# A change to a kernel

A Trainium2 kernel in raw Bass. Each change is traced through the code before it is run; then its result is given, and at the end why.

## The inputs

From the reference program:

~~~python
D_MODEL = 1024
BATCH = 1
SEQ = 256
DEPTH = 1
N_META = 16
BLOCK_Q = 128
EPS = 1e-6
MLA_HEADS = 8
MLA_Q_RANK = 256
MLA_KV_RANK = 256
MLA_NOPE_DIM = 64
MLA_ROPE_DIM = 32
MLA_V_DIM = 64
MLA_QK_DIM = MLA_NOPE_DIM + MLA_ROPE_DIM
ROPE_THETA = 10000.0
DIFF_HEADS = 4
DIFF_HEAD_DIM = 64
DIFF_V_DIM = 2 * DIFF_HEAD_DIM
DIFF_QK_WIDTH = DIFF_HEADS * 2 * DIFF_HEAD_DIM
DIFF_V_WIDTH = DIFF_HEADS * DIFF_V_DIM
NUM_BUCKETS = 32
MAX_DISTANCE = 128
_S1 = MLA_Q_RANK
_S2 = _S1 + MLA_KV_RANK
_S3 = _S2 + MLA_ROPE_DIM
_S4 = _S3 + DIFF_QK_WIDTH
_S5 = _S4 + DIFF_QK_WIDTH
IN_WIDTH = _S5 + DIFF_V_WIDTH
IN_SPLITS = (_S1, _S2, _S3, _S4, _S5)
MIX_WIDTH = MLA_HEADS * MLA_V_DIM + DIFF_V_WIDTH
PEER_HEADS = 8
PEER_N_KEYS = 128
PEER_N_EXPERTS = PEER_N_KEYS * PEER_N_KEYS
PEER_TOPK = 16
PEER_QUERY_DIM = 256
PEER_SUBKEY_DIM = PEER_QUERY_DIM // 2
PEER_CHUNK = 128
N_ATTN_HEADS = 8
HEAD_DIM = 64
ATTN_WIDTH = N_ATTN_HEADS * HEAD_DIM
N_CONV_GROUPS = 8
CONV_GROUP_DIM = 64
def setup_inputs(seed=0):
    out = dict(first_inputs(seed))
    for name, value in second_inputs(seed + 1).items():
        if name != "x":
            out[name + "_2"] = value
    return out
def setup_inputs(seed=0):
    import zlib
    import numpy as np
    out = dict(_drawn_inputs(seed))
    spreads = {}
    factors = {'mla_q_norm': 6.59,
     'mla_kv_norm': 6.169,
     'mla_qk_norm_q': 6.63,
     'mla_qk_norm_k': 6.446,
     'diff_q_norm': 2.882,
     'diff_k_norm': 3.148,
     'diff_subln': 7.587,
     'b_ada_2': 2.935,
     'norm1_g_2': 8.0,
     'norm2_g_2': 8.0,
     'b_merge_2': 22.513,
     'norm3_g_2': 64.0,
     'final_g_2': 7.941,
     'ffn_norm': 3.338,
     'w_attn_out_2': 3.8}
    for name, (base, spread) in spreads.items():
        noise = np.random.default_rng([zlib.crc32(name.encode()), seed]).standard_normal(out[name].shape)
        drawn = base * np.exp(spread * noise) if base else spread * noise
        out[name] = __import__('jax').numpy.asarray(drawn.astype(out[name].dtype))
    for name, factor in factors.items():
        out[name] = (out[name] * factor).astype(out[name].dtype)
    return out
~~~

## The kernel

This version passes the check below. Parts that the changes do not touch are left out, as marked.

~~~python
import math
from contextlib import ExitStack
import numpy as np
import concourse.bass as bass
from concourse import mybir
F32 = mybir.dt.float32
F32R = mybir.dt.float32r
U32 = mybir.dt.uint32
ACT = mybir.ActivationFunctionType
ALU = mybir.AluOpType
AX = mybir.AxisListType.X
P = 128
D = 1024
KD = D // P
SEQ, META = 256, 16
KEYS = META + SEQ
ROWS = (P, P, META)
COL0 = (META, META + P, 0)
QT = 2
EPS = 1e-6
NEG = -1e30
MH, MQR, MKVR, NOPE, ROPE, MV = 8, 256, 256, 64, 32, 64
QK = NOPE + ROPE
HALF = ROPE // 2
DH, DD = 4, 64
DV = 2 * DD
LAMBDA_INIT = 0.8 - 0.6 * math.exp(0.0)
BUCKETS, MAX_DIST = 32, 128
C_C, C_ROPE = 0, MQR + MKVR
C_DQ = C_ROPE + ROPE
C_DK = C_DQ + DH * 2 * DD
C_DV = C_DK + DH * 2 * DD
IN_W = C_DV + DH * DV
PH, NK, TOPK, PQ = 8, 128, 16, 256
SLOTS = PH * TOPK
FF = 2816
FT = FF // P
SH, SD = 8, 64
CW = 512
ADA_W = 256
class Signal:
    def __init__(self, sem):
        self.sem, self.sent = sem, 0
    def mark(self, ins):
        self.sent += 1
        ins.then_inc(self.sem, 1)
    def step(self, eng, ins):
        self.mark(ins)
        eng.wait_ge(self.sem, self.sent)
def bucket_one_hot():
    dist = KEYS - 1 - np.arange(KEYS + SEQ)
    n = np.maximum(dist, 0)
    exact = BUCKETS // 2
    large = exact + (np.log(np.maximum(n, 1).astype(np.float32) / np.float32(exact))
                     / np.float32(math.log(MAX_DIST / exact)) * np.float32(BUCKETS - exact)).astype(np.int32)
    bucket = np.where(n < exact, n, np.minimum(large, BUCKETS - 1))
    return ((bucket[None] == np.arange(BUCKETS)[:, None]) & (dist >= 0)[None]).astype(np.float32)
def rope_table():
    inv = np.float32(10000.0) ** (-np.arange(HALF, dtype=np.float32) / np.float32(HALF))
    ang = np.arange(KEYS, dtype=np.float32)[:, None] * inv[None]
    return np.concatenate([np.cos(ang), np.sin(ang)], 1).astype(np.float32)
def spread(ap, *shape):
    while len(ap.shape) < len(shape):
        ap = ap.unsqueeze(len(ap.shape))
    return ap.to_broadcast(list(shape))
def program(nc, t, out):
    ctx = ExitStack()
    with ctx:
        def sb(name, cols, dt=F32, rows=P):
            return ctx.enter_context(nc.sbuf_tensor(name, [rows, cols], dt))
        def sem(name):
            return ctx.enter_context(nc.semaphore(name))
        def signal(name):
            return Signal(sem(name))
        RING, SLOT = 6, 2048
        hx = sb("hx", QT * D)[:].rearrange("p (t d) -> p t d", t=QT)
# ... lines 77 to 83 left out
        stats = sb("stats", 128)[:]
# ... lines 85 to 91 left out
        small = sb("small", 256)[:]
        def area(tensor, at, cols):
            assert at + cols <= tensor.shape[1]
            return tensor[:, at:at + cols]
# ... lines 96 to 127 left out
        NM = 4
# ... lines 129 to 143 left out
        def table(n, dt=F32, cols=SLOTS):
            at = B0 + 7168 + P * n if n < 15 else C0 + 512 + P * (n - 15) if n < 19 else WR + P * (n - 19)
            tab = area(arena, at, cols)
            return tab if dt == F32 else tab.bitcast(dt)
# ... lines 148 to 155 left out
        GB = 8
# ... lines 157 to 164 left out
        CHUNK = KD // 2 * ADA_W
        ada_chunk = [[(area(ring, Y0 + 1536 + QT * D + KD * SEQ + i * CHUNK, CHUNK) if s == 0 else late[:, 3 * D + i * CHUNK:3 * D + (i + 1) * CHUNK])
                      .rearrange("p (k n) -> p k n", k=KD // 2) for i in range(2)] for s in range(3)]
        uT = area(arena, 0, KD * SEQ).rearrange("p (k n) -> p k n", k=KD)
        nrm = area(arena, 2048, QT * D).rearrange("p (t d) -> p t d", t=QT)
        silu = area(arena, 4096, 2 * SEQ).rearrange("p (b n) -> p b n", b=2)
        hT = area(arena, 4608, 4 * SEQ).rearrange("p (b n) -> p b n", b=4)
        part = area(arena, 5632, D)
        g_final = area(arena, 6656, D)
        at = [7680]
        def mix(cols, *dims):
            piece = area(arena, at[0], cols)
            at[0] += cols
            return piece.rearrange("p (a n) -> p a n", a=dims[0]) if dims else piece
        PAD = SEQ + 2
# ... lines 180 to 182 left out
        ZW = SEQ + P
        zx, zlog, zsp = (mix(4 * ZW, 4) for _ in range(3))
        assert at[0] <= B0
        def rounded(name, base, col, cols):
            return nc.alloc_sbuf_tensor_at(name, [P, cols], F32R, offset=base + 4 * col)[:]
        HI_AT = (7680, 9728, 11776, 13824, 17928, 19976)
# ... lines 189 to 192 left out
        u_lo = rounded("u_lo", arena_at, 0, KD * SEQ).rearrange("p (k n) -> p k n", k=KD)
        u_hi = rounded("u_hi", arena_at, 2048, KD * SEQ).rearrange("p (k n) -> p k n", k=KD)
# ... lines 195 to 199 left out
        psum = [ctx.enter_context(nc.psum_tensor(f"bank{i}", [P, 512], F32)) for i in range(8)]
        LB = 4
# ... lines 202 to 204 left out
        fill_dram = nc.dram_tensor("bias_by_distance", [4, KEYS + SEQ], F32, kind="Internal")
        SKEW = P * (KEYS + SEQ + 1)
        skew_dram = nc.dram_tensor("bias_by_distance_skewed", [DH, SKEW], F32, kind="Internal")
# ... lines 208 to 224 left out
        sums, roots = signal("sums"), signal("roots")
        dve, act = signal("dve"), signal("act")
        gains_ready, fill_ready = signal("gains_ready"), signal("fill_ready")
        xn_ready, c_row_ready = signal("xn_ready"), signal("c_row_ready")
        m_ready, p_ready = signal("m_ready"), signal("p_ready")
        a_ready, y_ready = signal("a_ready"), signal("y_ready")
        dk_ready, dq_ready = signal("dk_ready"), signal("dq_ready")
        head_ready = signal("head_ready")
        lam_sums, lam_exps = signal("lam_sums"), signal("lam_exps")
        stored = sem("stored")
        ld_wq = [sem(f"ld_wq{i}") for i in range(4)]
        ld_keys, ld_gffn = sem("ld_keys"), sem("ld_gffn")
        hn_ready, c_ready = signal("hn_ready"), signal("c_ready")
        ld_ada, ld_ada_bias = [sem(f"ld_ada{i}") for i in range(2)], sem("ld_ada_bias")
        gps, gps_go = signal("gps"), sem("gps_go")
        ada_ready, ada_full, ada_free, mod_ready = (signal(n) for n in ("ada_ready", "ada_full", "ada_free", "mod_ready"))
        hi_ready, lo_ready = signal("hi_ready"), signal("lo_ready")
        mix_hi_ready, mix_lo_ready, conv_in = signal("mix_hi_ready"), signal("mix_lo_ready"), signal("conv_in")
        u_hi_ready, u_split, h_order = signal("u_hi_ready"), signal("u_split"), signal("h_order")
        bests, softs, routed = signal("bests"), signal("softs"), signal("routed")
        rows_ld = [sem(f"rows_ld{i}") for i in range(GB)]
        rows_free = sem("rows_free")
        expert8_ready = signal("expert8_ready")
        n_ready = signal("n_ready")
        u_even, u_odd = signal("u_even"), signal("u_odd")
        flipped = signal("flipped")
        b_sums, b_roots = signal("b_sums"), signal("b_roots")
        w_ld = [sem(f"w_ld{i}") for i in range(RING)]
        gu_full, silu_ready, h_ready, down_done = (signal(n) for n in ("gu_full", "silu_ready", "h_ready", "down_done"))
        ffn_out = signal("ffn_out")
        x_full, x_act, x_dve = signal("x_full"), signal("x_act"), signal("x_dve")
        z_full, z_free, e_ready, sp_ready, prob_ready = (signal(n) for n in ("z_full", "z_free", "e_ready", "sp_ready", "prob_ready"))
        masked = signal("masked")
        log_ready, min_ready, conv_ready, merged_ready = (signal(n) for n in ("log_ready", "min_ready", "conv_ready", "merged_ready"))
        ld_final, out_ready = sem("ld_final"), signal("out_ready")
        dots_ready, acts_ready = signal("dots_ready"), signal("acts_ready")
        STEPS = [(tt, g) for tt in range(QT) for g in range(4)]
        def maps(g):
            return range(4) if g < 2 else range(0, 4, 2)
# ... lines 264 to 273 left out
        for tt in range(3):
            a_jobs += [("q", tt, n) for n in range(2) if tt < QT] + [("kv", tt, n) for n in range(2)]
        a_jobs += [("dv", tt) for tt in range(3)] + [("dkT", tt) for tt in range(3)] + [("dqT", tt) for tt in range(QT)]
        for tt in range(3):
            a_jobs += [("qT", tt, n) for n in range(2) if tt < QT] + [("kT", tt, n) for n in range(2)]
        for i, (tt, g) in enumerate(STEPS):
            a_jobs += [("pT", i, m) for m in maps(g)]
        d_jobs += [("hnT", tt, b) for tt in range(QT) for b in range(2)]
        ADA_JOBS = ("columns", 0, 1)
        a_jobs += [("ada", job) for job in ADA_JOBS]
        a_jobs += [("keysT", n) for n in range(4)]
        QUARTERS = ((0, 1, 2, 3), (3, 2, 1, 0))
        q_jobs = []
        for tt in range(QT):
# ... lines 288 to 292 left out
        def bank_of(job, at, lane):
            return lane[at[job] % LB]
        def open_bank(pe, job, at, lane, free):
            if at[job] >= LB:
                pe.wait_ge(free.sem, at[job] - LB + 1)
            return bank_of(job, at, lane)
        def full_bank(eng, job, at, lane, full):
            eng.wait_ge(full.sem, at[job] + 1)
            return bank_of(job, at, lane)
# ... lines 302 to 310 left out
        ROWS_OF = {("x", 2): META, ("c", 2): META, ("dk", 2): META, ("k", 2): META}
        BLOCKS = FT // 2
        MIX = [("in", n) for n in range(20)] + [("conv", n) for n in range(2)] + [("attn", n) for n in range(2)] + [("out", n) for n in range(4)]
        FIRST = (0, 3 * BLOCKS + len(MIX))
        MIX0 = 3 * BLOCKS
        MIX_COLS = [256 * n for n in (*range(6, 12), *range(0, 6), *range(12, 20))]
# ... lines 317 to 322 left out
        def ffn_slot(f, parity, c):
            return (FIRST[f] + 3 * parity + c) % RING
        def landed(f, i, parity, c):
            return i * 16 + 16 * ((FIRST[f] + 3 * parity + c) // RING + 1)
        def split_count(f, b, c):
            base = f * 3 * BLOCKS
            if isinstance(b, int) and (b == 0 and c < 2 or b == BLOCKS - 1 and c == 2):
                return base + (c + 1 if c < 2 else 3 * BLOCKS)
            return b * 3 + (base + (0, 1, 5)[c])
        IN = 20
        def mix_slot(n):
            return (MIX0 + n) % RING
        def mix_hi_of(n):
            if n < 14:
                return mix_hi[("sga", "sgb")[n % 2]]
            return mix_hi[{14: "conv", 15: "sgb"}.get(n, ("conv", "qk")[n % 2])]
        def each_block(eng, tile, split):
            def both(i, parity, last=False):
                b = i * 2 + parity
                tile(b * 2, 2 * parity)
                if not last:
                    for c in range(2):
                        split(i + 1 if parity else i, 1 - parity, c)
                tile(b * 2 + 1, 2 * parity + 1)
                split(i, parity, 2)
# ... lines 348 to 355 left out
        def _(sp):
# ... lines 357 to 404 left out
            def ffn_loads(f):
                w_gu = t[f"ffn{f + 1}_w_gu_2"][0].rearrange("(k p) n -> p k n", p=P)
                w_down = t[f"ffn{f + 1}_w_down_2"][0].rearrange("(j p) n -> p j n", p=P)
                def block_loads(b, parity, waits):
                    for c in range(3):
                        slot = (FIRST[f] + 3 * parity + c) % RING
                        waits(b, parity, c)
                        dst = w_slots[slot].rearrange("p (k n) -> p k n", k=KD if c < 2 else 2)
                        src = w_gu[:, :, bass.ds(b * 256 + c * FF, 256)] if c < 2 else w_down[:, bass.ds(b * 2, 2), :]
                        sp.dma_start(dst, src).then_inc(w_ld[slot], 16)
                def first(b, parity, c):
                    n = 3 * b + c
                    if f == 0 and n < 2:
                        sp.wait_ge(d_full.sem, d_at["yT", QT - 1, 1] + 1)
                    elif f == 0 and n < 4:
                        sp.wait_ge(hn_ready.sem, QT)
                    elif f == 0:
                        sp.wait_ge(routed.sem, QT)
                    else:
                        mix_slot_used(len(MIX) - RING + n)
                def steady(b, parity, c):
                    if c < 2:
                        sp.wait_ge(gu_full.sem, b * 2 + (f * FT - 2))
                    else:
                        sp.wait_ge(down_done.sem, b * 2 + (f * FT - 2))
# ... lines 430 to 435 left out
            def mix_slot_used(n):
                kind, m = MIX[n]
                job = {"in": ("in", m), "conv": ("ya", 2 * m + 1), "attn": ("yb", 2 * m + 1), "out": ("wo", m)}[kind]
                sp.wait_ge(x_full.sem, x_at[job] + 1)
# ... lines 440 to 454 left out
            for tt in range(QT):
                sp.wait_ge(out_ready.sem, tt + 1)
                sp.dma_start(out[0, tt * P:(tt + 1) * P], nrm[:, tt]).then_inc(stored, 16)
            sp.wait_ge(stored, 16 * QT)
        @block.gpsimd
        def _(pool):
# ... lines 461 to 483 left out
            ADA_OPS = 4
            CHUNKS = D // ADA_W
            def load_ada(s, m, i, half):
                ks = slice(half * KD // 2, (half + 1) * KD // 2)
                gp.dma_start(ada_chunk[s][half], w_ada[:, ks, bass.ds(i * ADA_W + (3 * s + m) * D, ADA_W)]).then_inc(ld_ada[half], 16)
            def sum_ada(s, m, i, half):
                pool.wait_ge(ld_ada[half], i * 16 + ((3 * s + m) * CHUNKS * 16 + 16))
                c = ada_chunk[s][half]
                dst = ada_sum[s][m][:, bass.ds(i * ADA_W, ADA_W)]
                ops = [(c, c, spread(c_act[:, half * KD // 2:(half + 1) * KD // 2], P, KD // 2, ADA_W), ALU.mult)]
                ops += [(c[:, 0:w], c[:, 0:w], c[:, w:2 * w], ALU.add) for w in (2, 1)]
                ops += [(dst, dst, c[:, 0], ALU.add)]
                for n, (o, x, y_, op) in enumerate(ops):
                    if n == ADA_OPS - 1:
                        pool.sem_inc(gps_go, 1)
                    gp.tensor_tensor(o, x, y_, op).then_inc(gps.sem, 1)
                    pool.wait_ge(gps.sem, i * (2 * ADA_OPS) + (gps.sent + half * ADA_OPS + n + 1))
# ... lines 501 to 521 left out
            def final_scale(s):
                if s == 0:
                    pool.wait_ge(a_free.sem, a_at["ada", "columns"] + 1)
                else:
                    pool.wait_ge(ada_free.sem, len(ADA_JOBS) * (s - 1) + 1)
                g = GAIN[f"norm{s + 1}_g_2"]
                gps.step(pool, gp.tensor_scalar(mod[:, s, 1], mod[:, s, 1], 1.0, None, ALU.add))
                mod_ready.mark(gp.tensor_tensor(mod[:, s, 1], mod[:, s, 1], gains[:, g:g + KD], ALU.mult))
# ... lines 530 to 533 left out
            for phase, (src, tt) in enumerate((("peer_u", 0), ("peer_u", 1), ("peer_v", 0), ("peer_v", 1))):
# ... lines 535 to 537 left out
                with gp.Fori(0, SLOTS // (2 * GB)) as i:
                    for half in range(2):
                        first = (i * 2 + (phase * (SLOTS // GB) + half)) * GB
                        pool.wait_ge(rows_free, first + 1)
                        idx = expert8[:, half * GB:(half + 1) * GB]
                        gp.tensor_copy(idx, expert[tt][:, bass.ds((i * 2 + half) * GB, GB)]).then_inc(expert8_ready.sem, 1)
                        pool.wait_ge(expert8_ready.sem, i * 2 + (phase * (SLOTS // GB) + half + 1))
                        for j in range(GB):
                            pool.wait_ge(rows_free, first + (j + 1))
                            pool.wait_ge(routed.sem, tt + 1)
                            gp.indirect_dma_start(out=rows[:, j], out_offset=None, in_=weights,
# ... lines 549 to 554 left out
        def _(sc_e):
            ac = nc.scalar
            def root(name, rows=P):
                k, cols, width = norm_at[name]
                sc_e.wait_ge(sums.sem, k + 1)
                roots.mark(ac.activation(rstd[0:rows, cols], stats[0:rows, cols], ACT.Sqrt, bias=eps[0:rows], scale=1.0 / width))
            def evac(job, pairs, scale=1.0):
                bank = full_bank(sc_e, job, a_at, lane_a, a_full)
                for dst, src in pairs(bank):
                    last = ac.activation(dst, src, ACT.Copy, scale=scale)
                a_free.mark(last)
            ac.dma_start(w_slot[0], t["w_in"][0].rearrange("(k p) n -> p k n", p=P)[:, :, C_C:C_C + 512]).then_inc(ld_c, 16)
            sc_e.wait_ge(consts.sem, 9)
            for tt in range(3):
                root(("x", tt), ROWS[tt])
            sc_e.wait_ge(gains_ready.sem, 1)
            c_ready.mark(ac.activation(c_act, gains[:, GAIN["c_2"]:GAIN["c_2"] + KD], ACT.Silu))
            for tt in range(3):
# ... lines 573 to 589 left out
                    def kv(b):
                        b = b[0:ROWS[tt], :].rearrange("p (h c) -> p h c", h=4)
                        k4 = k_row[0:ROWS[tt], tt].rearrange("p (h c) -> p h c", h=MH)[:, 4 * n:4 * n + 4, 0:NOPE]
                        v4 = v_row[0:ROWS[tt], tt].rearrange("p (h c) -> p h c", h=MH)[:, 4 * n:4 * n + 4]
                        return [(k4, b[:, :, 0:NOPE]), (v4, b[:, :, NOPE:])]
# ... lines 595 to 608 left out
            for tt in range(3):
# ... lines 610 to 615 left out
                for n in range(2):
                    evac(("kT", tt, n), lambda b: [(kT[0:QK, 4 * n:4 * n + 4, COL0[tt]:COL0[tt] + r],
                                                    b[0:QK, 0:4 * r].rearrange("p (h n) -> p h n", h=4))],
                         scale=gains[0:QK, GAIN["mla_qk_norm_k"]:GAIN["mla_qk_norm_k"] + 1])
            sc_e.wait_ge(lam_sums.sem, 1)
            lam_exps.mark(ac.activation(lam[:, 2:4], lam[:, 0:2], ACT.Exp))
            for i in range(len(STEPS) + 1):
                if i < len(STEPS):
                    tt, g = STEPS[i]
                    nk = META + P * (tt + 1)
                    sc_e.wait_ge(m_ready.sem, i + 1)
                    if i >= 2:
                        sc_e.wait_ge(a_full.sem, a_at["pT", i - 2, maps(STEPS[i - 2][1])[-1]] + 1)
                    for m in range(4):
                        last = ac.activation(pb[i % 2][:, m, 0:nk], sc[i % 2][:, m, 0:nk], ACT.Exp,
# ... lines 631 to 633 left out
                if i:
                    tt, g = STEPS[i - 1]
                    if i >= 2:
                        sc_e.wait_ge(d_full.sem, d_at["o", i - 2] + 1)
                    for m in maps(g):
                        s = m
# ... lines 640 to 642 left out
            for job in ADA_JOBS:
                if job == "columns":
                    evac(("ada", job), lambda b: [(mod[:, 0, 0:2], b[:, 0:2 * KD].rearrange("p (m k) -> p m k", m=2))])
                else:
                    evac(("ada", job), lambda b: [(gates[0][:, job * 512:(job + 1) * 512], b[:, :])], scale=0.5)
            root("h1")
            for n in range(4):
                evac(("keysT", n), lambda b: [(keysT[:, 4 * n:4 * n + 4], b[:, :].rearrange("p (s n) -> p s n", s=4))])
            for job in q_jobs:
                what, tt, n = job
                dst = pqT[:, 4 * n:4 * n + 4, P * tt:P * tt + P] if what == "pq" else ps[tt][:, 4 * n:4 * n + 4]
                evac(job, lambda b: [(dst, b[:, :].rearrange("p (s n) -> p s n", s=4))])
            def soft(tt):
                sc_e.wait_ge(bests.sem, tt + 1)
                softs.mark(ac.activation(gate[tt], gate[tt], ACT.Exp))
            for tt in range(QT):
                soft(tt)
            for tt in range(QT):
                sc_e.wait_ge(dots_ready.sem, tt + 1)
                acts_ready.mark(ac.activation(dots[tt], dots[tt], ACT.Gelu))
            def round_slot(f):
                def split(i, parity, c):
                    slot = ffn_slot(f, parity, c)
                    sc_e.wait_ge(w_ld[slot], landed(f, i, parity, c))
                    ac.activation(w_hi[slot], w_slots[slot], ACT.Copy).then_inc(hi_ready.sem, 1)
                return split
            for c in range(2):
                round_slot(0)(0, 0, c)
            def norm_part(s):
                b = slice(2 * s, 2 * s + 2)
                sc_e.wait_ge(b_sums.sem, s + 1)
                b_roots.mark(ac.activation(rstd[:, b], stats[:, b], ACT.Sqrt, bias=eps, scale=1.0 / D))
                if s == 3:
                    return
                sc_e.wait_ge(mod_ready.sem, s + 1)
                for j in (1, 3):
                    sc_e.wait_ge(flipped.sem, 4 * s + j + 1)
                    for k in (2 * j, 2 * j + 1):
                        u_odd.mark(ac.activation(uT[:, k], psum[j][:, (k % 2) * SEQ:(k % 2 + 1) * SEQ], ACT.Identity,
                                                 scale=mod[:, s, 1, k:k + 1], bias=mod[:, s, 0, k:k + 1]))
                sc_e.wait_ge(u_odd.sem, u_odd.sent)
                for j in (1, 3):
                    last = ac.activation(u_hi[:, 2 * j:2 * j + 2], uT[:, 2 * j:2 * j + 2], ACT.Copy)
                u_hi_ready.mark(last)
            def silu_part(f):
                def tile(j, c):
                    sc_e.wait_ge(gu_full.sem, j + (f * FT + 1))
                    if f or not isinstance(j, int) or j >= 2:
                        sc_e.wait_ge(h_ready.sem, j + (f * FT - 1))
                    ac.activation(silu[:, c % 2], psum[c][:, 0:SEQ], ACT.Silu).then_inc(silu_ready.sem, 1)
                each_block(ac, tile, round_slot(f))
            def ada_out(s):
                for n, job in enumerate(ADA_JOBS):
                    sc_e.wait_ge(ada_full.sem, len(ADA_JOBS) * (s - 1) + n + 1)
                    if job == "columns":
                        ada_free.mark(ac.activation(mod[:, s, 0:2], psum[n][:, 0:2 * KD].rearrange("p (m k) -> p m k", m=2), ACT.Copy))
                    else:
                        ada_free.mark(ac.activation(gates[s][:, job * 512:(job + 1) * 512], psum[n][:, :], ACT.Copy, scale=(0.5, 1.0, 0.5)[s]))
            norm_part(0)
            silu_part(0)
            def round_mix(n):
                slot = mix_slot(n)
                sc_e.wait_ge(w_ld[slot], 16 * ((MIX0 + n) // RING + 1))
                if n == 14:
                    sc_e.wait_ge(conv_in.sem, 1)
                mix_hi_ready.mark(ac.activation(mix_hi_of(n), w_slots[slot], ACT.Copy))
            for n in range(2):
# ... lines 710 to 712 left out
            def x_out(n):
                sc_e.wait_ge(x_full.sem, n + 1)
                if n + 2 < IN:
                    round_mix(n + 2)
# ... lines 717 to 731 left out
            def soft_part(r):
                sc_e.wait_ge(min_ready.sem, r + 1)
                act.step(sc_e, ac.activation(zx, zx, ACT.Exp))
                e_ready.mark(ac.activation(zx, zx, ACT.Ln, bias=1.0))
            def prob_part(r):
                sc_e.wait_ge(log_ready.sem, r + 1)
                prob_ready.mark(ac.activation(zx, zlog, ACT.Exp))
            for n in range(6):
# ... lines 740 to 750 left out
            for n in range(14, IN):
                x_out(n)
            sc_e.wait_ge(x_full.sem, x_at["wo", 0] + 1)
            for c in range(2):
                round_slot(1)(0, 0, c)
# ... lines 756 to 760 left out
        def _(pe):
            te = nc.tensor
            def d_bank(job):
                return open_bank(pe, job, d_at, lane_d, d_free)
            def a_bank(job):
                return open_bank(pe, job, a_at, lane_a, a_free)
            def flip(bank, at, src, rows, cols):
                return te.transpose(bank[0:cols, at:at + rows], src, ident[0:rows, 0:rows])
# ... lines 769 to 780 left out
            def chunk(name, rhs, width, tiles):
                for tt in tiles:
                    bank = a_bank((name, tt))
                    pe.wait_ge(d_free.sem, d_at["nT", tt, 1] + 1)
                    for k in range(KD):
                        last = te.matmul(bank[0:ROWS[tt], 0:width], nT[:, k, COL0[tt]:COL0[tt] + ROWS[tt]], rhs[:, k],
                                         start=(k == 0), stop=(k == KD - 1))
                    a_full.mark(last)
# ... lines 789 to 893 left out
            def over_partitions(bank, s, job):
                if job == "columns":
                    for col in range(2 * KD):
                        m, k = divmod(col, KD)
                        last = te.matmul(bank[:, col:col + 1], ada_sum[s][m][:, k * P:(k + 1) * P], ones[:, 0:1], start=True, stop=True)
                    return last
                return te.matmul(bank[:, :], ones, ada_sum[s][2][:, job * 512:(job + 1) * 512], start=True, stop=True)
# ... lines 901 to 944 left out
                                             hnT[:, k, P * tt:P * tt + P], start=(k == 0), stop=(k == KD - 1))
                    else:
                        last = te.matmul(bank[:, j * NK:(j + 1) * NK], pqT[:, 4 * n + j, P * tt:P * tt + P], keysT[:, 4 * n + j], start=True, stop=True)
                a_full.mark(last)
            def transposed_norm(s):
                for j in range(4):
                    for tt in range(QT):
                        if j == 0:
                            pe.wait_ge(n_ready.sem, QT * s + tt + 1)
                    for a in range(2):
                        for tt in range(QT):
                            last = flip(psum[j], a * SEQ + tt * P, nrm[:, tt, (2 * j + a) * P:(2 * j + a + 1) * P], P, P)
                    flipped.mark(last)
                pe.wait_ge(u_even.sem, 4 * (s + 1))
                pe.wait_ge(u_odd.sem, 4 * (s + 1))
                pe.wait_ge(u_split.sem, s + 1)
            THREE = ((0, 0), (0, 1), (1, 0))
            def ffn(f):
                def up(j, c, i):
                    if f or not isinstance(j, int) or j >= 4:
                        pe.wait_ge(h_ready.sem, j + (f * FT - 3))
                    parity = c // 2
                    for w in range(2):
                        if c % 2 == 0:
                            pe.wait_ge(lo_ready.sem, split_count(f, i * 2 + parity, w))
                        slot = ffn_slot(f, parity, w)
                        weight = [x.rearrange("p (k n) -> p k n", k=KD) for x in (w_hi[slot], w_lo[slot])]
                        for k in range(KD):
                            for n, (a, b) in enumerate(THREE):
                                last = te.matmul(psum[c][:, w * SEQ:(w + 1) * SEQ], weight[a][:, k, (c % 2) * P:(c % 2 + 1) * P], (u_hi, u_lo)[b][:, k],
                                                 start=(k == 0 and n == 0), stop=(k == KD - 1 and n == 2), skip_group_check=True)
                    last.then_inc(gu_full.sem, 1)
                def down(j, c, i, first=False, final=False):
                    pe.wait_ge(h_ready.sem, j + (f * FT + 1))
                    parity = c // 2
                    if c % 2 == 0:
                        pe.wait_ge(lo_ready.sem, split_count(f, i * 2 + parity, 2))
                    slot = ffn_slot(f, parity, 2)
                    weight = [x.rearrange("p (j n) -> p j n", j=2) for x in (w_hi[slot], w_lo[slot])]
                    for tt in range(QT):
                        for m, (a, b) in enumerate(THREE):
                            for n in range(2):
                                last = te.matmul(psum[4 + 2 * tt + n][:, :], (h_hi, h_lo)[a][:, c, tt * P:(tt + 1) * P],
                                                 weight[b][:, c % 2, n * 512:(n + 1) * 512],
                                                 start=first and m == 0, stop=final and m == 2, skip_group_check=True)
                    last.then_inc(down_done.sem, 1)
                for j in range(4):
                    up(j, j, 0)
                    if j >= 2:
                        down(j - 2, j - 2, 0, first=(j == 2))
                with te.Fori(1, 5) as i:
                    for c in range(4):
                        up(i * 4 + c, c, i)
                        if c >= 2:
                            down(i * 4 + (c - 2), c - 2, i)
                        else:
                            down(i * 4 + (c - 2), c + 2, i - 1)
                for j in (20, 21):
                    up(j, j % 4, 5)
                    down(j - 2, (j - 2) % 4, 4)
                down(20, 0, 5)
                down(21, 1, 5, final=True)
            def modulation(s):
                pe.wait_ge(ada_ready.sem, s + 1)
                for n, job in enumerate(ADA_JOBS):
                    ada_full.mark(over_partitions(psum[n], s, job))
                pe.wait_ge(ada_free.sem, len(ADA_JOBS) * s)
# ... lines 1012 to 1016 left out
            def x_bank(job):
                n = x_at[job]
                if 4 <= n < 24:
                    pe.wait_ge(x_act.sem, n - 3)
                elif n >= 24:
                    pe.wait_ge(x_dve.sem, n - 23)
                return psum[4 + n % 4]
            def z_bank(job):
                n = z_at[job]
                if n >= 4:
                    pe.wait_ge(z_free.sem, n - 3)
                return psum[n % 4]
            def weight(n, width):
                slot = (MIX0 + n) % RING
                pe.wait_ge(w_ld[slot], 16 * ((MIX0 + n) // RING + 1))
                return w_slots[slot].rearrange("p (k n) -> p k n", k=2048 // width)
            def project(n):
                pe.wait_ge(mix_lo_ready.sem, n + 1)
                w = [x.rearrange("p (k n) -> p k n", k=KD) for x in (mix_hi_of(n), w_lo[mix_slot(n)])]
                u = (u_hi, u_lo)
                bank = x_bank(("in", n))
                for a in range(2):
                    cols = slice(a * P, (a + 1) * P)
                    for k in range(KD):
                        for m, (i, j) in enumerate(THREE):
                            start, stop = k == 0 and m == 0, k == KD - 1 and m == 2
                            if 4 <= n < 6:
                                last = te.matmul(bank[:, a * 256:(a + 1) * 256], u[i][:, k, cols], w[j][:, k], start=start, stop=stop)
                            else:
                                last = te.matmul(bank[:, a * SEQ:(a + 1) * SEQ], w[i][:, k, cols], u[j][:, k], start=start, stop=stop)
                x_full.mark(last)
            def z_maps(r):
                for h in range(4):
                    bank = z_bank(("z", r, h))
                    pair, c = (4 * r + h) // 2, SD * (h % 2)
                    rows_ = slice(c, c + SD)
                    te.matmul(bank[:, 0:SEQ], skT[rows_, pair, 0:P], sqT[rows_, pair], start=True, stop=True)
                    z_full.mark(te.matmul(bank[:, SEQ:ZW], skT[rows_, pair, P:], sqT[rows_, pair, P:], start=True, stop=True))
            def remainders(r):
                pe.wait_ge(sp_ready.sem, r + 1)
                for h in range(4):
                    bank = z_bank(("rem", r, h))
                    te.matmul(bank[:, 0:SEQ], later, zsp[:, h, 0:SEQ], start=True, stop=False, skip_group_check=True)
                    te.matmul(bank[:, P:SEQ], ones, zsp[:, h, SEQ:ZW], start=False, stop=True, skip_group_check=True)
                    z_full.mark(te.matmul(bank[:, SEQ:ZW], later, zsp[:, h, SEQ:ZW], start=True, stop=True, skip_group_check=True))
            def attend(r):
                pe.wait_ge(masked.sem, r + 1)
                bank = z_bank(("o", r))
                for h in range(4):
                    c, at_ = SD * (h % 2), SEQ * (h // 2)
                    vc = slice((4 * r + h) * SD, (4 * r + h + 1) * SD)
                    te.matmul(bank[c:c + SD, at_:at_ + SEQ], sv_row[:, 0, vc], zx[:, h, 0:SEQ], start=True, stop=False, skip_group_check=True)
                    last = te.matmul(bank[c:c + SD, at_ + P:at_ + SEQ], sv_row[:, 1, vc], zx[:, h, SEQ:ZW], start=False, stop=True, skip_group_check=True)
                z_full.mark(last)
# ... lines 1071 to 1113 left out
        def _(ve):
            v = nc.vector
            def take(job):
                return full_bank(ve, job, d_at, lane_d, d_full)
            def step(ins):
                dve.step(ve, ins)
            def sum_squares(name, src, rows=P):
                k, cols, width = norm_at[name]
                n = cols.stop - cols.start
                sq = tmp[0:rows, 0:n * width].rearrange("p (g w) -> p g w", g=n)
                step(v.tensor_tensor(sq, src, src, ALU.mult))
                assert sums.sent == k
                sums.step(ve, v.tensor_reduce(stats[0:rows, cols], sq, AX, ALU.add))
            def invert(name, rows=P):
                k, cols, width = norm_at[name]
                ve.wait_ge(roots.sem, k + 1)
                step(v.reciprocal(rstd[0:rows, cols], rstd[0:rows, cols]))
                return rstd[0:rows, cols]
# ... lines 1132 to 1184 left out
            def half_heads(name, tt, c, ready):
                r = ROWS[tt]
                src = pr[0:r, tt, c:c + 512].rearrange("p (g w) -> p g w", w=DD)
                if ready is None:
                    sum_squares((name, tt), src, r)
                else:
                    ready.mark(v.tensor_tensor(src, src, spread(invert((name, tt), r), r, 8, DD), ALU.mult))
# ... lines 1192 to 1202 left out
            def heads(which, tt):
                row = (q_row if which == "q" else k_row)[0:ROWS[tt], tt]
                return row.rearrange("p (h c) -> p h c", h=MH)
# ... lines 1206 to 1321 left out
            def per_head(tab):
                return tab.rearrange("p (h k) -> p h k", h=PH)
            def top_keys(tt, part):
                segs = range(4 * part, 4 * part + 4)
                ve.wait_ge(a_free.sem, a_at["ps", tt, part] + 1)
                top16([ps[tt][:, s] for s in segs], [top_v[:, s] for s in segs], [top_i[:, s] for s in segs])
            def top_pairs(tt, part):
                pair = top_v.rearrange("p (h s) k -> p h s k", s=2)
                cand = wide[0]
                if part == 0:
                    step(v.tensor_copy(top_f, top_i))
                    step(v.tensor_tensor(cand, spread(pair[:, :, 0], P, PH, TOPK, TOPK),
                                         pair[:, :, 1].unsqueeze(2).to_broadcast([P, PH, TOPK, TOPK]), ALU.add))
                heads = range(4 * part, 4 * part + 4)
                top16([cand[:, h].rearrange("p a b -> p (a b)") for h in heads], [per_head(best)[:, h] for h in heads],
                      [per_head(flat)[:, h] for h in heads])
                if part == 1:
                    bests.mark(v.tensor_tensor(per_head(gate[tt]), per_head(best), spread(per_head(best)[:, :, 0], P, PH, TOPK), ALU.subtract))
            def pick(tt, half):
                idx_pair = top_f.rearrange("p (h s) k -> p h s k", s=2)
                op, arg, dst = ((ALU.logical_shift_right, 4, e_hi), (ALU.bitwise_and, TOPK - 1, e_lo))[half]
                step(v.tensor_scalar(half_i, flat, arg, None, op))
                step(v.tensor_copy(half_f, half_i))
                step(v.tensor_tensor(wide[1], spread(per_head(half_f), P, PH, TOPK, TOPK),
                                     iota16[:, 0:TOPK].unsqueeze(1).unsqueeze(1).to_broadcast([P, PH, TOPK, TOPK]), ALU.is_equal))
                step(v.tensor_tensor(wide[1], wide[1], idx_pair[:, :, half].unsqueeze(2).to_broadcast([P, PH, TOPK, TOPK]), ALU.mult))
                step(v.tensor_reduce(per_head(dst), wide[1], AX, ALU.add))
                if half == 1:
                    step(v.scalar_tensor_tensor(out=e_hi, in0=e_hi, scalar=float(NK), in1=e_lo, op0=ALU.mult, op1=ALU.add))
                    routed.step(ve, v.tensor_copy(expert[tt], e_hi))
            def normalize(tt):
                ve.wait_ge(softs.sem, tt + 1)
                z = slot8[:, 16:16 + PH]
                step(v.tensor_reduce(z, per_head(gate[tt]), AX, ALU.add))
                step(v.reciprocal(z, z))
                step(v.tensor_tensor(per_head(gate[tt]), per_head(gate[tt]), spread(z, P, PH, TOPK), ALU.mult))
            def dot_groups(tt, first, count):
                base = dve.sent
                with v.Fori(0, count) as i:
                    at = i + (tt * GROUPS + first)
                    for j in range(GB):
# ... lines 1363 to 1365 left out
                        v.tensor_tensor_reduce(out=prod[:, j % 2], in0=rows[:, j], in1=hn[:, tt], scale=1.0, scalar=0.0, op0=ALU.mult,
                                               op1=ALU.add, accum_out=slot8[:, j:j + 1]).then_inc(rows_free, 1)
                    ve.wait_ge(rows_free, at * GB + 2 * GB)
                    v.tensor_copy(dots[tt][:, bass.ds((i + first) * GB, GB)], slot8[:, 0:GB]).then_inc(dve.sem, 1)
                    ve.wait_ge(dve.sem, i + (base + 1))
                dve.sent += count
            GROUPS = SLOTS // GB
# ... lines 1373 to 1394 left out
            def lo_slot(f):
                def split(i, parity, c):
                    slot = ffn_slot(f, parity, c)
                    ve.wait_ge(hi_ready.sem, split_count(f, i * 2 + parity, c))
                    v.tensor_tensor(w_lo[slot], w_slots[slot], w_hi[slot].bitcast(F32), ALU.subtract).then_inc(lo_ready.sem, 1)
                return split
            base = dve.sent
            for tt in range(QT):
# ... lines 1403 to 1410 left out
                with v.Fori(0, SLOTS // GB) as i:
                    ve.wait_ge(rows_free, (i + at) * GB + GB)
                    v.tensor_copy(slot8[:, 0:GB], gate[tt][:, bass.ds(i * GB, GB)]).then_inc(dve.sem, 1)
                    ve.wait_ge(dve.sem, i + (base + 1))
                    for j in range(GB):
                        ve.wait_ge(rows_ld[j], (i + at) * 16 + 16)
                        ve.wait_ge(rows_free, (i + at) * GB + (GB + j))
                        v.scalar_tensor_tensor(out=hx[:, tt], in0=rows[:, j], scalar=slot8[:, j:j + 1], in1=hx[:, tt],
                                               op0=ALU.mult, op1=ALU.add).then_inc(rows_free, 1)
                dve.sent += SLOTS // GB
            ve.wait_ge(rows_free, GB + 2 * QT * SLOTS)
            def split_mix(*slots):
                for n in slots:
                    ve.wait_ge(mix_hi_ready.sem, n + 1)
                    slot = mix_slot(n)
                    mix_lo_ready.mark(v.tensor_tensor(w_lo[slot], w_slots[slot], mix_hi_of(n).bitcast(F32), ALU.subtract))
            def norm_rows(s):
                for tt in range(QT):
                    ins = v.tensor_tensor_reduce(out=part, in0=hx[:, tt], in1=hx[:, tt], scale=1.0, scalar=0.0, op0=ALU.mult, op1=ALU.add,
                                                 accum_out=stats[:, 2 * s + tt:2 * s + tt + 1])
                    (step if tt == 0 else lambda x: b_sums.step(ve, x))(ins)
                ve.wait_ge(b_roots.sem, s + 1)
                b = rstd[:, 2 * s:2 * s + 2]
                step(v.reciprocal(b, b))
                if s == 3:
                    ve.wait_ge(ld_final, 16)
                    for tt in range(QT):
                        out_ready.mark(v.scalar_tensor_tensor(out=nrm[:, tt], in0=hx[:, tt], scalar=b[:, tt:tt + 1], in1=g_final, op0=ALU.mult, op1=ALU.mult))
                    return
                for tt in range(QT):
                    n_ready.mark(v.tensor_scalar(nrm[:, tt], hx[:, tt], b[:, tt:tt + 1], None, ALU.mult))
                if s == 1:
                    split_mix(0, 1)
                ve.wait_ge(mod_ready.sem, s + 1)
                if s:
                    ve.wait_ge(ada_free.sem, len(ADA_JOBS) * s)
                for j in (0, 2):
                    ve.wait_ge(flipped.sem, 4 * s + j + 1)
                    for k in (2 * j, 2 * j + 1):
                        u_even.mark(v.tensor_scalar(uT[:, k], psum[j][:, (k % 2) * SEQ:(k % 2 + 1) * SEQ], mod[:, s, 1, k:k + 1],
                                                    mod[:, s, 0, k:k + 1], ALU.mult, ALU.add))
                ve.wait_ge(u_even.sem, u_even.sent)
                ve.wait_ge(flipped.sem, 4 * s + 4)
                for j in (0, 2):
                    last = v.tensor_copy(u_hi[:, 2 * j:2 * j + 2], uT[:, 2 * j:2 * j + 2])
                step(last)
                ve.wait_ge(u_hi_ready.sem, s + 1)
                u_split.mark(v.tensor_tensor(u_lo, uT, u_hi.bitcast(F32), ALU.subtract))
            def add_gated(bank, s, tt, cols):
                w = cols.stop - cols.start
                step(v.tensor_tensor(part[:, 0:w], bank, gates[s][:, cols], ALU.mult))
                return v.tensor_tensor(hx[:, tt, cols], hx[:, tt, cols], part[:, 0:w], ALU.add)
            def ffn_rows(f):
                def tile(j, c):
                    ve.wait_ge(silu_ready.sem, j + (f * FT + 1))
                    if f or not isinstance(j, int) or j >= 4:
                        ve.wait_ge(down_done.sem, j + (f * FT - 3))
                    order = j * 2 + (2 * f * FT)
                    v.tensor_tensor(hT[:, c], silu[:, c % 2], psum[c][:, SEQ:], ALU.mult).then_inc(h_order.sem, 1)
                    ve.wait_ge(h_order.sem, order + 1)
                    v.tensor_copy(h_hi[:, c], hT[:, c]).then_inc(h_order.sem, 1)
                    ve.wait_ge(h_order.sem, order + 2)
                    v.tensor_tensor(h_lo[:, c], hT[:, c], h_hi[:, c].bitcast(F32), ALU.subtract).then_inc(h_ready.sem, 1)
                each_block(v, tile, lo_slot(f))
                ve.wait_ge(down_done.sem, (f + 1) * FT)
                for tt in range(QT):
                    for n in range(2):
                        step(add_gated(psum[4 + 2 * tt + n][:, :], 2 * f, tt, slice(n * 512, (n + 1) * 512)))
                ffn_out.mark(v.tensor_copy(small[:, 0:1], small[:, 1:2]))
            norm_rows(0)
            ffn_rows(0)
            norm_rows(1)
            def scores_out(r):
                for h in range(4):
                    ve.wait_ge(z_full.sem, z_at["z", r, h] + 1)
                    bank = psum[z_at["z", r, h] % 4]
                    v.tensor_scalar(zlog[:, h], bank[:, 0:ZW], SD ** -0.5, 0.0, ALU.mult, ALU.min)
                    z_free.mark(v.tensor_scalar(zsp[:, h], bank[:, 0:ZW], SD ** -0.5, 0.0, ALU.mult, ALU.max))
                ve.wait_ge(z_free.sem, z_free.sent)
                min_ready.mark(v.tensor_tensor(zx, zlog, zsp, ALU.subtract))
            def seen_only(x):
                for c in (0, SEQ):
                    last = v.tensor_tensor(x[:, :, c:c + P], x[:, :, c:c + P], seen.unsqueeze(1).to_broadcast([P, 4, P]), ALU.mult)
                return last
            def softplus(r):
                ve.wait_ge(e_ready.sem, r + 1)
                v.tensor_tensor(zlog, zlog, zx, ALU.subtract)
                step(v.tensor_tensor(zsp, zsp, zx, ALU.add))
                sp_ready.mark(seen_only(zsp))
            def logs(r):
                for h in range(4):
                    ve.wait_ge(z_full.sem, z_at["rem", r, h] + 1)
                    bank = psum[z_at["rem", r, h] % 4]
                    z_free.mark(v.tensor_tensor(zlog[:, h], zlog[:, h], bank[:, 0:ZW], ALU.subtract))
                ve.wait_ge(z_free.sem, z_free.sent)
                log_ready.mark(v.tensor_copy(small[:, 0:1], small[:, 1:2]))
                ve.wait_ge(prob_ready.sem, r + 1)
                masked.mark(seen_only(zx))
            def heads_out(r):
                ve.wait_ge(z_full.sem, z_at["o", r] + 1)
                z_free.mark(v.tensor_copy(oT[:, 2 * r:2 * r + 2], psum[z_at["o", r] % 4][:, :].rearrange("p (a n) -> p a n", a=2)))
# ... lines 1512 to 1556 left out
_INS = ['x', 'meta_tokens', 'rel_bias', 'attn_norm', 'w_in', 'mla_q_norm', 'mla_w_uq', 'mla_kv_norm', 'mla_w_ukv',
# ... lines 1558 to 1562 left out
def kernel(**inputs):
# ... lines 1564 to 1569 left out
    for name in _INS:
        a = _np.ascontiguousarray(inputs[name])
        arrays[f"in_{name}_dram"] = a
        tensors[name] = nc.dram_tensor(f"in_{name}_dram", a.shape, _mybir.dt.from_np(a.dtype), kind="ExternalInput").ap()
    out = nc.dram_tensor("out_0_dram", (1, SEQ, D), _mybir.dt.float32, kind="ExternalOutput").ap()
# ... lines 1575 to 1578 left out
~~~

## The check

Each version is built for the chip and then run in the instruction-level simulator with its race detector on. The run must end, and the outputs must be finite and agree with the reference within bounds. A version can fail by a data race, a semaphore race, a deadlock, NaN or inf, wrong values, a read of memory that it has not written, or a refusal by the build. The simulator fills memory that was never written with NaN and refuses most reads of bytes that still belong to an earlier tile.

## Change 1, to the kernel above

~~~diff
--- before.py
+++ after.py
@@ -240,6 +240,7 @@
         ada_ready, ada_full, ada_free, mod_ready = (signal(n) for n in ("ada_ready", "ada_full", "ada_free", "mod_ready"))
         hi_ready, lo_ready = signal("hi_ready"), signal("lo_ready")
         mix_hi_ready, mix_lo_ready, conv_in = signal("mix_hi_ready"), signal("mix_lo_ready"), signal("conv_in")
+        hx_ready = signal("hx_ready")
         u_hi_ready, u_split, h_order = signal("u_hi_ready"), signal("u_split"), signal("h_order")
         bests, softs, routed = signal("bests"), signal("softs"), signal("routed")
         rows_ld = [sem(f"rows_ld{i}") for i in range(GB)]
@@ -670,6 +671,8 @@
                 round_slot(0)(0, 0, c)
             def norm_part(s):
                 b = slice(2 * s, 2 * s + 2)
+                sc_e.wait_ge(hx_ready.sem, s + 1)
+                act.step(sc_e, ac.activation(nrm[:, 1], hx[:, 1], ACT.Square, accum_out=stats[:, 2 * s + 1:2 * s + 2]))
                 sc_e.wait_ge(b_sums.sem, s + 1)
                 b_roots.mark(ac.activation(rstd[:, b], stats[:, b], ACT.Sqrt, bias=eps, scale=1.0 / D))
                 if s == 3:
@@ -957,7 +960,10 @@
                     flipped.mark(last)
                 pe.wait_ge(u_even.sem, 4 * (s + 1))
                 pe.wait_ge(u_odd.sem, 4 * (s + 1))
-                pe.wait_ge(u_split.sem, s + 1)
+                pe.wait_ge(u_split.sem, 2 * s + 1)
+            def second_half(s, k, first):
+                if first and k == KD // 2:
+                    pe.wait_ge(u_split.sem, 2 * s + 2)
             THREE = ((0, 0), (0, 1), (1, 0))
             def ffn(f):
                 def up(j, c, i):
@@ -970,6 +976,7 @@
                         slot = ffn_slot(f, parity, w)
                         weight = [x.rearrange("p (k n) -> p k n", k=KD) for x in (w_hi[slot], w_lo[slot])]
                         for k in range(KD):
+                            second_half(2 * f, k, isinstance(j, int) and j == 0 and w == 0)
                             for n, (a, b) in enumerate(THREE):
                                 last = te.matmul(psum[c][:, w * SEQ:(w + 1) * SEQ], weight[a][:, k, (c % 2) * P:(c % 2 + 1) * P], (u_hi, u_lo)[b][:, k],
                                                  start=(k == 0 and n == 0), stop=(k == KD - 1 and n == 2), skip_group_check=True)
@@ -1038,6 +1045,7 @@
                 for a in range(2):
                     cols = slice(a * P, (a + 1) * P)
                     for k in range(KD):
+                        second_half(1, k, n == 0 and a == 0)
                         for m, (i, j) in enumerate(THREE):
                             start, stop = k == 0 and m == 0, k == KD - 1 and m == 2
                             if 4 <= n < 6:
@@ -1425,10 +1433,9 @@
                     slot = mix_slot(n)
                     mix_lo_ready.mark(v.tensor_tensor(w_lo[slot], w_slots[slot], mix_hi_of(n).bitcast(F32), ALU.subtract))
             def norm_rows(s):
-                for tt in range(QT):
-                    ins = v.tensor_tensor_reduce(out=part, in0=hx[:, tt], in1=hx[:, tt], scale=1.0, scalar=0.0, op0=ALU.mult, op1=ALU.add,
-                                                 accum_out=stats[:, 2 * s + tt:2 * s + tt + 1])
-                    (step if tt == 0 else lambda x: b_sums.step(ve, x))(ins)
+                hx_ready.mark(v.tensor_copy(small[:, 0:1], small[:, 1:2]))
+                b_sums.step(ve, v.tensor_tensor_reduce(out=part, in0=hx[:, 0], in1=hx[:, 0], scale=1.0, scalar=0.0, op0=ALU.mult,
+                                                       op1=ALU.add, accum_out=stats[:, 2 * s:2 * s + 1]))
                 ve.wait_ge(b_roots.sem, s + 1)
                 b = rstd[:, 2 * s:2 * s + 2]
                 step(v.reciprocal(b, b))
@@ -1455,7 +1462,8 @@
                     last = v.tensor_copy(u_hi[:, 2 * j:2 * j + 2], uT[:, 2 * j:2 * j + 2])
                 step(last)
                 ve.wait_ge(u_hi_ready.sem, s + 1)
-                u_split.mark(v.tensor_tensor(u_lo, uT, u_hi.bitcast(F32), ALU.subtract))
+                for ks in (slice(0, 4), slice(4, 8)):
+                    u_split.mark(v.tensor_tensor(u_lo[:, ks], uT[:, ks], u_hi[:, ks].bitcast(F32), ALU.subtract))
             def add_gated(bank, s, tt, cols):
                 w = cols.stop - cols.start
                 step(v.tensor_tensor(part[:, 0:w], bank, gates[s][:, cols], ALU.mult))
~~~

### Trace

1. The hunks, in order.
- A new Signal `hx_ready`, one more semaphore.
- ScalarE `norm_part(s)`: a wait on `hx_ready`, then a Square of `hx[:, 1]` into `nrm[:, 1]` with its sum in `stats[:, 2s+1]`, stepped on `act`.
- TensorE `transposed_norm`: the `u_split` threshold becomes 2s+1. A new helper `second_half` waits for 2s+2.
- `up` and `project`: a call to `second_half` before each k.
- VectorE `norm_rows`: a marker copy on `small[:, 0:1]`. The reduce of tile 1 is gone; tile 0 keeps `part` and `stats[:, 2s]` under `b_sums`.
- VectorE split: one `u_lo` subtraction becomes two, over k 0–3 and 4–7, each marking `u_split`.

2. Semaphore count. The page gives 256 semaphores per NeuronCore (the Trainium skill, architecture page). The printed declarations, with several lists of four to eight, come to somewhat more than one hundred. One more is no visible strain.

3. `hx_ready` values. `norm_rows(s)` marks once per s, so after s = 0, 1, 2, 3 it stands at 1, 2, 3, 4. ScalarE waits for s+1. Could the two engines block each other? VectorE marks before it reaches `ve.wait_ge(b_roots.sem, s + 1)`, and its `b_sums` step waits only on itself. ScalarE previously stopped at `b_sums` in the same place. The order is hx_ready, Square and b_sums, b_roots: no cycle.

4. Is `hx[:, 1]` final when Square reads it?
- At s = 0, VectorE has passed `ve.wait_ge(rows_free, GB + 2 * QT * SLOTS)`, after all the gather accumulations.
- At s = 1 and 3, each `add_gated` result in `ffn_rows` is inside `step`, so it is complete before the marker is issued.
- At s = 2, the "wo" additions lie in lines left out. The marker follows them on VectorE, whose queue is strict FIFO. The code relies on such a later increment elsewhere: the unstepped `zlog` subtraction in `softplus` is followed by a step on `zsp`. The old reduce read the same `hx` at the same point.

5. `nrm[:, 1]` as scratch. `nrm` starts at arena column 2048 with 2048 columns, and `u_hi` is placed at `arena_at` column 2048. Tile 1 covers columns 3072–4095, which is `u_hi` for k 4–7. Could TensorE still be reading it?
- s = 1: VectorE waited `down_done` at FT = 22 before its additions. TensorE issues every `up` before `down(21)`, and matmuls complete in program order (the Trainium skill, TensorE page).
- s = 2: all `project` calls precede the "wo" results that feed `hx`.
- s = 3: `down_done` at 44 covers ffn 1.
- s = 0: earlier users of that space are in lines left out. The former VectorE write of `nrm` came after `b_roots`, and its knowledge of other engines was VectorE's own order plus ScalarE's. The new write has ScalarE's waits plus VectorE's order through `hx_ready`, the same set for the engines other than these two.

6. Later writes to `nrm[:, 1]`. VectorE's `tensor_scalar`, or the final product at s = 3, comes after `b_roots`. ScalarE issues the Sqrt only after `act.step` has waited for Square. The overwrite is ordered, and the stores follow `out_ready`.

7. `stats`. VectorE writes column 2s and ScalarE column 2s+1. The Sqrt reads both, after `b_sums` = s+1 and the completed step. `act.step` counts statically, and no printed ScalarE loop changes `act`. Square takes SBUF fp32 in and out. An accumulator output is part of ACTIVATE by the ScalarE page. Tile 1's sum of D squares is scaled by 1/D as before.

8. `u_split` values. The marks are two per s: 1, 2 for s = 0; 3, 4 for s = 1; 5, 6 for s = 2.
- `transposed_norm(s)` waits for 1, 3, 5.
- `ffn(0)` calls `second_half(0, …)`, waiting for 2. `project(0)` waits for 4. `ffn(1)` uses s = 2 and waits for 6.
Each wait sits at k = 4 of the first product: j = 0, w = 0 in `up`, or n = 0, a = 0 in `project`. Inside `Fori`, j is not an int, so nothing is added there. Is `project(0)` the first projection? The driver is left out; `x_out(n)` and `x_full` count in n order from zero.

9. The early start. For k 0–3 TensorE reads `u_hi[:, 0:4]` and `u_lo[:, 0:4]`. All `u_hi` writes precede the first split: VectorE has stepped j = 0, 2 and waited `u_hi_ready` for j = 1, 3. The second subtraction writes `u_lo[:, 4:8]`, in place over `uT[:, 4:8]`, columns 1024–2047. The regions are disjoint. `gu_full` and `x_full` are signalled only after the second wait, so ScalarE consumers see nothing earlier than the full product.

10. Any other user of `u_split` would now see doubled counts. The printed lines show none; some driver lines are left out.

11. The marker copy. At s = 1 and s = 3 it directly follows `ffn_out.mark(v.tensor_copy(small[:, 0:1], small[:, 1:2]))`, with no wait between. Both write column 0 on VectorE. Is that a race? The source column is untouched and both store the same value. The queue is strict FIFO and the pages' same-engine hazard is read after write, whereas here nothing reads column 0 between. The old code stepped the first reduce before the second rewrote `part`, which hints at caution over overlapping writes, so this stays a real doubt. At s = 2 the last printed `small` copy is that of `logs`, with the `prob_ready` wait behind it. At s = 0 the source column's writer is in omitted lines; the passing `ffn_rows(0)` copy reads the same column later with no printed write between.

12. Weighing. The counts close, and the aliasing of `nrm` with `u_hi` is the riskiest new access. It is closed by `ve.wait_ge(down_done.sem, (f + 1) * FT)` ahead of the `hx_ready` mark. The remaining doubt is the unwaited back-to-back write to `small[:, 0:1]`, ordered only by VectorE's in-order pipeline. The likelier forecast is a pass, with a data race as the alternative.

Verdict before the run: it passes the check (chance of passing: 60 in 100).

### Result

The version failed with a data race.

~~~text
RaceCondition: Single-core race (core 0)
WRITE(small) without proper synchronization with prior op WRITE(small) which is DVE instruction #1473, but this WRITE is only synchronized with DVE instructions through #1472.
Prior Instruction I-7893 : DVE TensorCopy wait:S[dve]>=260 out=[dt.float32@small_set:[[256, 128], [1, 1]]] in=[dt.float32@small_set+1:[[256, 128], [1, 1]]]  update:S[ffn_out]++1
Current Instruction I-7894 : DVE TensorCopy out=[dt.float32@small_set:[[256, 128], [1, 1]]] in=[dt.float32@small_set+1:[[256, 128], [1, 1]]]  update:S[hx_ready]++1
~~~

## Why change 1 failed

Another version passed the same check. Against the failing version:

~~~diff
--- before.py
+++ after.py
@@ -1433,7 +1433,7 @@
                     slot = mix_slot(n)
                     mix_lo_ready.mark(v.tensor_tensor(w_lo[slot], w_slots[slot], mix_hi_of(n).bitcast(F32), ALU.subtract))
             def norm_rows(s):
-                hx_ready.mark(v.tensor_copy(small[:, 0:1], small[:, 1:2]))
+                hx_ready.mark(v.tensor_copy(small[:, 254:255], small[:, 1:2]))
                 b_sums.step(ve, v.tensor_tensor_reduce(out=part, in0=hx[:, 0], in1=hx[:, 0], scale=1.0, scalar=0.0, op0=ALU.mult,
                                                        op1=ALU.add, accum_out=stats[:, 2 * s:2 * s + 1]))
                 ve.wait_ge(b_roots.sem, s + 1)
~~~

`ffn_rows(0)` ends with `ffn_out.mark(v.tensor_copy(small[:, 0:1], small[:, 1:2]))`. The change makes `norm_rows(1)` open with `hx_ready.mark(v.tensor_copy(small[:, 0:1], small[:, 1:2]))`. These are I-7893 and I-7894: neighbours on VectorE, both writing column 0. `mark` only increments; it does not wait. The last wait is I-7893's own `S[dve]>=260`, from the stepped `add_gated`. So I-7894 is ordered only through DVE #1472, and the prior write is #1473.

The deciding rule comes from the message: a second write to the same bytes on VectorE needs a wait covering the first write's completion, or an explicit drain. On VectorE queue order between the two writes does not count.

The repair's only hunk writes `small[:, 254:255]`, so the two outputs no longer overlap. That removes the reported pair rather than hiding it. Successive writes of column 254 are separated by `b_sums.step` and the `b_roots` wait, and the version passed.

A chip would not be harmed by this pair: both copies store the same source column, and nothing stands between them in VectorE's queue, so column 0 ends the same in either order. Only the checker objects. The same adjacency at s = 3 was not run.

The trace in hindsight. Step 11 reached the exact pair, asked "Is that a race?" and leaned towards no because "both store the same value" and "The queue is strict FIFO", though it kept "a real doubt". Neither bears on the check, which looks at bytes and waits. That the known stale-data hazard is read after write was taken to clear write after write, without support.

The printed code showed the answer. `mark` has no `wait_ge`, while `step` has. In the passing kernel the `ffn_out` copy was followed by a reduce into `part` and `stats`, stepped on `dve`, so column 0 was not rewritten before a wait on a later VectorE instruction. The old loop likewise stepped the first reduce before the second rewrote `part`; step 11 noticed this and kept its doubt, but step 12 still forecast a pass.

Step 12 then ranked the `nrm` aliasing as riskiest, though its waits close and the passing version keeps it. The `down_done` wait that step 12 names as closing it covers only s = 1 and s = 3, as step 5 itself shows. Step 2's count is also off: the printed declarations make 89 semaphores with `hx_ready`, not over one hundred. This is harmless.

To carry over. When an added marker copy reuses a scratch column, find the previous writer of that column on the same engine and require a wait on that writer, or on a later compute instruction of its queue, or an explicit drain, between the two. For two VectorE writes, equal values and queue order do not satisfy this race detector.
